# A change to a kernel

A Trainium2 kernel in raw Bass. Each change is traced through the code before it is run; then its result is given, and at the end why.

## The inputs

From the reference program:

~~~python
D_MODEL = 1024
BATCH = 1
SEQ = 512
DEPTH = 2
DEC_BATCH = 8
DEC_SEQ = 1
PAST_LEN = 1024
PAGE_SIZE = 128
N_A_LAYERS = DEPTH // 2
N_B_LAYERS = DEPTH - N_A_LAYERS
RET_HEADS = 4
RET_DK = D_MODEL // RET_HEADS
RET_DV = D_MODEL // RET_HEADS
RET_CHUNK = 128
MLA_HEADS = 8
QK_NOPE = D_MODEL // MLA_HEADS
QK_ROPE = 64
V_HEAD = D_MODEL // MLA_HEADS
Q_LORA = D_MODEL // 4
KV_LORA = D_MODEL // 4
MLA_BLOCK_Q = 128
MLA_SCALE = (QK_NOPE + QK_ROPE) ** -0.5
N_EXPERTS = 16
N_GROUPS = 4
EXPERTS_PER_GROUP = N_EXPERTS // N_GROUPS
TOP_K = 2
D_EXPERT = D_MODEL // 2
ROPE_THETA = 10000.0
EPS = 1e-6
NEG = -1e30
kernel_name = "yoco_retention_mla_grouped_moe_step"
~~~

The reference program's inputs, by name, type and shape:

~~~text
x_prompt: float32 [1, 512, 1024]
x_sample: float32 [8, 1, 1024]
c_prompt: float32 [1, 1024]
c_sample: float32 [8, 1024]
state_ret: float32 [1, 8, 4, 256, 256]
cache_ckv: float32 [80, 128, 256]
cache_kpe: float32 [80, 128, 64]
page_table: int32 [8, 8]
w_ada: float32 [2, 1024, 6144]
b_ada: float32 [2, 6144]
norm_mix_g: float32 [2, 1024]
norm_ffn_g: float32 [2, 1024]
ret_w_in: float32 [1, 1024, 4096]
ret_gn_g: float32 [1, 1024]
ret_w_out: float32 [1, 1024, 1024]
kv_w_ada: float32 [1024, 2048]
kv_b_ada: float32 [2048]
kv_norm_g: float32 [1024]
mla_w_dkv: float32 [1024, 320]
mla_kv_norm_g: float32 [256]
mla_w_uk: float32 [8, 128, 256]
mla_w_uv: float32 [8, 128, 256]
mla_w_dq: float32 [1, 1024, 256]
mla_q_norm_g: float32 [1, 256]
mla_w_uq: float32 [1, 256, 1536]
mla_w_o: float32 [1, 1024, 1024]
router_w: float32 [1024, 16]
router_bias: float32 [16]
moe_w_gate: float32 [2, 16, 1024, 512]
moe_w_up: float32 [2, 16, 1024, 512]
moe_w_down: float32 [2, 16, 512, 1024]
shared_w_gate: float32 [2, 1024, 512]
shared_w_up: float32 [2, 1024, 512]
shared_w_down: float32 [2, 512, 1024]
final_norm_g: float32 [1024]
~~~

## The kernel

This version passes the check below. Parts that the changes do not touch are left out, as marked.

~~~python
from contextlib import ExitStack
import numpy as np
import concourse.bass as bass
from concourse import mybir
F32 = mybir.dt.float32
I32 = mybir.dt.int32
ALU = mybir.AluOpType
ACT = mybir.ActivationFunctionType
AX = mybir.AxisListType
P = 128
D = 1024
DT = D // P
NP, NS = 512, 8
HALF, HP, HS = 260, 256, 4
T = NP + NS
PAST = 1024
RH, RD = 4, 256
MH, NOPE, ROPE, LAT = 8, 128, 64, 256
NE, NG, EG = 16, 4, 4
FE = 512
FT = FE // P
PAGE, NPAGE = 128, 8
MLA_SCALE = (NOPE + ROPE) ** -0.5
EPS = 1e-6
NSEQ = 1 + NS
ADA_UNITS = 28
# ... lines 27 to 32 stand in the diff
          ("iota8", 8), ("selq", 2 * P)]
AT, _at = {}, 0
for _n, _w in WIDTHS:
    AT[_n] = (_at, _w)
# ... lines 37 to 41 left out
def shape_tables():
# ... lines 43 to 49 left out
    put("ones", np.ones((P, P)))
    put("inv256", np.full((P, P), 1 / RD))
    put("tri", p[:, None] < p[None, :])
    g = 1 - np.exp2(-5.0 - np.arange(RH))
# ... lines 54 to 83 left out
def build(nc, A, O):
    ctx = ExitStack()
    with ctx:
# ... lines 87 to 92 left out
        hT = sb("hT", [P, DT, 2, HALF])
# ... lines 94 to 113 left out
        PS = ctx.enter_context(nc.psum_tensor("PS", [P, 8, 512], F32))
# ... lines 115 to 117 left out
        ident, ones, inv256, tri = cst("ident"), cst("ones"), cst("inv256"), cst("tri")
# ... lines 119 to 140 left out
        qT, kT = c1(2, T), c1(2, T)
# ... lines 142 to 164 left out
        shT = c2(FT, 2, HALF)
        R = {n: c2(5, NE) for n in "sc sel oh1 oh2 a b M pos slot t".split()}
# ... lines 167 to 170 left out
        cnt, ov, ova, ovb, dlt, base16 = (c2(NE) for _ in range(6))
# ... lines 172 to 181 left out
        uvT = c3(MH, 2, P)
# ... lines 183 to 198 left out
        olat = c4(2, NP)
# ... lines 200 to 212 left out
        orow = [Carve(arena[:, :], 0)(D), Carve(arena[:, :], D)(D)]
        h_dram = [nc.dram_tensor(f"h_rows{l}", (T, D), F32, kind="Internal").ap() for l in range(2)]
        y_dram = nc.dram_tensor("y_rows", (MAXBLK * P, D), F32, kind="Internal").ap()
# ... lines 216 to 219 left out
        group_done = sem("group_done")
# ... lines 221 to 226 left out
        q_ready, k_ready, km_ready, st_updated, o_ready, oc_ready, osq_ready, y_ready = (
            sem(n) for n in ("q_ready", "k_ready", "kmask_ready", "states_updated", "o_ready", "o_centered",
                             "o_squared", "y_ready"))
        st_out, ss_out = sem("state_p_out"), [sem(f"state_s_out{i}") for i in range(RH)]
        z_ready, z_out = sem("zeros_ready"), sem("zeros_out")
        outs_done = sem("latents_out")
        L = []
        for l in range(2):
            names = ("sc_zeroed logits_ready scores_ready mask_ready shT_ready route_ready tab_zero tab_zeroed scattered tab_in "
                     "th_done w_used ht_done hb_ready sg_ready hid_ready hidT_ready yout_ready "
                     "idxc_ready idxc_seen comb_ready loop_end").split()
            d = {n: sem(f"{n}_{l}") for n in names}
            for n, k in (("rows_out", 2), ("w_in", 6), ("gathered", 2), ("stored", 2), ("got", 4)):
                d[n] = [sem(f"{n}{i}_{l}") for i in range(k)]
            L.append(d)
        msq_ready, ckv_ready, kpe_ready, cq_ready = (
            sem(n) for n in ("latent_squares_ready", "ckv_ready", "kpe_ready", "cq_ready"))
# ... lines 244 to 252 left out
        def flat(g):
            return g.rearrange("p a b -> p (a b)")
# ... lines 255 to 266 left out
        def _(pe):
            def claim(name, who):
                n = len(group_who)
                group_no[name] = n
                if n >= 4:
                    w, c = group_who[n - 4]
                    pe.wait_ge(took[w], c)
                freed_by[who] += 1
                group_who.append((who, freed_by[who]))
                return pair(n)
            def taken(name):
                w, c = group_who[group_no[name]]
                pe.wait_ge(took[w], c)
            def load(name, parts):
                k = len(loads)
                load_no[name] = k
                slot = k % 6
                loads.append((name, slot, parts))
                slot_count[slot] += 16 * (len(parts) if parts else 2 * NPAGE)
                landed[name] = slot_count[slot]
                pe.wait_ge(slot_in[slot], slot_count[slot])
                return W[:, slot, :]
            def used(name):
                last_group[load_no[name]] = len(group_who)
            def mm(out, lhsT, rhs, start=True, stop=True):
                return pe.matmul(out, lhsT=lhsT, rhs=rhs, start=start, stop=stop)
            def project(name, who, lhs, rhs, m=P):
                g = claim(name, who)
                for a in range(2):
                    for k in range(len(lhs)):
                        if rhs is h_all:
                            need_h(k)
                        last = mm(g[0:m, a, 0:HALF], lhs[k], rhs[k][:, a, :], k == 0, k == len(lhs) - 1)
                last.then_inc(group_done, 1)
            def w3(w, t, n):
                return w[:, 0:t * n].rearrange("p (t n) -> p t n", t=t)
            ktile = lambda a: a.rearrange("(t p) n -> p t n", p=P)
# ... lines 304 to 347 left out
            g = flat(claim("cols", "dve"))
            pe.transpose(g[:, 0:N_BIAS], brows[0:N_BIAS, :], ident[0:N_BIAS, 0:N_BIAS])
            pe.transpose(g[:, N_BIAS:N_BIAS + N_GAIN], grows[0:N_GAIN, :], ident[0:N_GAIN, 0:N_GAIN])
            mm(g[:, 512:512 + NE], ones[0:1, :], rbrow[0:1, :]).then_inc(group_done, 1)
            pe.wait_ge(csilu_ready, 1)
            g = flat(claim("cs", "act"))
# ... lines 354 to 357 left out
            taken("cs")
# ... lines 359 to 361 left out
            for i in range(5):
                g = flat(claim(("x", i), "dve"))
                n = P if i < 4 else NS
                for t in range(DT):
                    last = pe.transpose(g[:, t * P:t * P + n], xrows[0:n, i, t * P:(t + 1) * P], ident[0:n, 0:n])
                last.then_inc(group_done, 1)
            fill(3)
# ... lines 369 to 386 stand in the diff
                        last = mm(g[:, i * RD:(i + 1) * RD], h_tile(k, i), w[:, k, 0:RD],
                                  k == 0, k == DT - 1)
                last.then_inc(group_done, 1)
                g = flat(claim(("vs", h), "act"))
                for k in range(DT):
                    last = mm(g[0:NS, 0:RD], h_tile(k, 4), w[:, k, 0:RD], k == 0, k == DT - 1)
                last.then_inc(group_done, 1)
                for t in range(2):
                    c = RD + t * P
                    project(("g", h, t), "act", [w[:, k, c:c + P] for k in range(DT)], h_all)
                used(("vg", h))
                fill()
                pe.wait_ge(k_ready, h + 1)
                g = flat(claim(("kt", h), "act"))
                for j in range(4):
                    for t in range(2):
                        last = pe.transpose(g[:, j * RD + t * P:j * RD + (t + 1) * P], kT[:, t, j * P:(j + 1) * P],
                                            ident)
                last.then_inc(group_done, 1)
                g = flat(claim(("ks", h), "dve"))
# ... lines 407 to 409 left out
                pe.wait_ge(q_ready, h + 1)
# ... lines 411 to 445 left out
                g = claim(("os", h), "act")
                for a in range(2):
                    for d in range(2):
                        for j in range(4):
                            b = 4 * a + j
                            last = mm(g[32 * j:32 * j + 32, a, 0:RD],
                                      qT[:, d, NP + b:NP + b + 1].broadcast_to([P, 32]), S[:, b, d, :],
                                      d == 0, d == 1)
                last.then_inc(group_done, 1)
                used(("S", h))
                fill()
                taken(("os", h))
                g = flat(claim(("ot", h), "dve"))
# ... lines 459 to 463 left out
                pe.wait_ge(o_ready, h + 1)
                project(("mu", h), "dve", [inv256] * 2, [two(oT[:, t, :]) for t in range(2)])
                fill()
# ... lines 467 to 472 stand in the diff
                for t in range(DT):
                    project(("y", h, t), "dve", [w[:, k, t * P:(t + 1) * P] for k in range(2)],
                            [yT[:, k, :, :] for k in range(2)])
                used(("wout", h))
            fill(ADA_UNITS)
            def moe(l):
                s = L[l]
# ... lines 480 to 482 left out
                for i in range(5):
                    g = flat(claim(("ht", l, i), "act"))
# ... lines 485 to 491 left out
                g = claim(("rt", l), "act")
                for k in range(DT):
                    j = k % 4
                    for a in range(2):
                        last = mm(g[32 * j:32 * j + 32, a, 0:HALF], rw[:, k, :], hT[:, k, a, :], k < 4, k >= 4)
                last.then_inc(group_done, 1)
                taken(("rt", l))
                g = flat(claim(("ru", l), "dve"))
# ... lines 500 to 503 left out
                last.then_inc(group_done, 1)
                w1 = w3(load(("wsg", l), [(lambda w: w3(w, DT, FE), ktile(A["shared_w_gate"][l]))]), DT, FE)
                w2 = w3(load(("wsu", l), [(lambda w: w3(w, DT, FE), ktile(A["shared_w_up"][l]))]), DT, FE)
# ... lines 507 to 525 stand in the diff
                base = len(loads) % 6
                s["base"] = base
                s["prior"] = len(loads)
                for w_, c_ in group_who[-4:]:
# ... lines 530 to 536 left out
                wd = [W[:, (base + 3 * u + 2) % 6, :].rearrange("p (t n) -> p t n", t=FT) for u in range(2)]
# ... lines 538 to 541 left out
                def up_or_gate(out, u, w, ks):
                    for k in ks:
                        last = mm(out, hbT[u][:, k, :], w[:, k, :], k == 0, k == DT - 1)
                    return last
                def block_of(b, u, nth, land, first=False, last_block=False):
# ... lines 547 to 549 left out
                    pe.wait_ge(s["w_in"][3 * u + 1], nth * 16 + 16)
# ... lines 551 to 553 left out
                    if not last_block:
                        pe.wait_ge(s["w_in"][3 * (1 - u)], land)
# ... lines 556 to 566 left out
                    pe.wait_ge(s["w_in"][3 * u + 2], nth * 16 + 16)
                    pe.wait_ge(s["hidT_ready"], b + 1)
                    if not first:
                        pe.wait_ge(s["yout_ready"], b)
                    for n in range(2):
                        for f in range(FT):
                            last = mm(psY[:, n, :], hidT[:, f, :], wd[u][:, f, n * 512:(n + 1) * 512],
                                      f == 0, f == FT - 1)
                    last.then_inc(s["w_used"], 1)
                pe.sem_inc(s["w_used"], 1)
                pe.wait_ge(s["gathered"][0], 16)
                turn_h(0)
                pe.wait_ge(s["w_in"][0], 16)
                pe.wait_ge(s["hb_ready"], 1)
                up_or_gate(psG, 0, wg[0], range(DT)).then_inc(s["w_used"], 1)
                block_of(0, 0, 0, 16, first=True)
                pe.wait_ge(s["route_ready"], 1)
                turns = pe.value_load(niter[0:1, 0:1], min_val=NE // 2 - 1, max_val=MAXBLK // 2 - 1)
                with pe.Fori(0, turns) as it:
                    block_of(it * 2 + 1, 1, it, it * 16 + 32)
# ... lines 587 to 592 stand in the diff
                    n = P if i < 4 else NS
                    for t in range(DT):
                        last = pe.transpose(g[:, t * P:t * P + n],
# ... lines 596 to 601 left out
            w = w3(load("dkv", [(lambda w: w3(w, DT, LAT + ROPE), ktile(A["mla_w_dkv"]))]), DT, LAT + ROPE)
            for t in range(2):
                project(("z", t), "act", [w[:, k, t * P:(t + 1) * P] for k in range(DT)], h_all)
            project("zk", "act", [w[:, k, LAT:LAT + ROPE] for k in range(DT)], h_all, ROPE)
            used("dkv")
            taken("zk")
            project("kr", "dve", [cst("rot")[0:ROPE, :]], [zk[0:ROPE, :, :]], ROPE)
            pe.wait_ge(msq_ready, 1)
            project("zss", "act", [ones] * 2, [msq[:, t, :, :] for t in range(2)])
# ... lines 611 to 623 left out
            w = w3(load("dq", [(lambda w: w3(w, DT, LAT), ktile(A["mla_w_dq"][0]))]), DT, LAT)
            for t in range(2):
                project(("cq", t), "act", [w[:, k, t * P:(t + 1) * P] for k in range(DT)], h_all)
            used("dq")
            w = w3(load("uv", [(lambda w: w3(w, MH, LAT), A["mla_w_uv"].rearrange("h v c -> v h c"))]), MH, LAT)
            for half in range(2):
                g = flat(claim(("uv", half), "act"))
# ... lines 631 to 634 left out
            used("uv")
            pe.wait_ge(msq_ready, 2)
            project("qss", "act", [ones] * 2, [msq[:, t, :, :] for t in range(2)])
            pe.wait_ge(cq_ready, 1)
            QW = NOPE + ROPE
# ... lines 640 to 654 stand in the diff
                for name, chunks in SCORES:
                    g = flat(claim((name, h), "act"))
                    for i, at in chunks:
                        o = g[:, at:at + (i + 1) * P]
                        for t in range(2):
# ... lines 660 to 667 stand in the diff
                    for i, at in chunks:
                        for j in range(i + 1):
# ... lines 670 to 675 stand in the diff
                    for j in range(4):
# ... lines 677 to 687 stand in the diff
                pages = {}
                for j in range(4):
                    b = 4 * q + j
                    pages[b] = w3(load(("pages", b), None), NPAGE, LAT + ROPE)
                    for t in range(3):
                        g = flat(claim(("kt3", b, t), "act" if t % 2 else "dve"))
# ... lines 694 to 697 left out
                    for t in range(3):
                        taken(("kt3", b, t))
                    g = flat(claim(("sp", b), "dve"))
                    for t in range(3):
                        m = P if t < 2 else ROPE
                        for c in range(4):
                            last = mm(g[32 * c:32 * c + 32, 0:256], qsl[0:m, t, b, :],
# ... lines 705 to 707 left out
                g = flat(claim(("sn", q), "dve"))
# ... lines 709 to 764 left out
        def _(act):
# ... lines 766 to 771 left out
            def grp(name):
                return group(act, "act", name)
            freed = took["act"]
            cp = lambda o, i, **k: act.activation(o, i, ACT.Copy, **k)
            act.dma_start(C[:, 0:FIRST], A["tables"][:, 0:FIRST]).then_inc(s_tab, 16)
            act.dma_start(crow[0:1, :], A["c_prompt"]).then_inc(s_c, 16)
            act.dma_start(crow[1:NSEQ, :], A["c_sample"]).then_inc(s_c, 16)
            rows = lambda a: a.rearrange("(t p) -> t p", p=P)
            act.dma_start(brows[0:96, :], A["b_ada"].rearrange("l (t p) -> (l t) p", p=P)).then_inc(s_rows, 16)
            act.dma_start(brows[96:112, :], rows(A["kv_b_ada"])).then_inc(s_rows, 16)
            act.dma_start(grows[G_MIX:G_FFN, :], A["norm_mix_g"].rearrange("l (t p) -> (l t) p", p=P)).then_inc(s_rows, 16)
            act.dma_start(grows[G_FFN:G_KV, :], A["norm_ffn_g"].rearrange("l (t p) -> (l t) p", p=P)).then_inc(s_rows, 16)
            act.dma_start(grows[G_KV:G_GN, :], rows(A["kv_norm_g"])).then_inc(s_rows, 16)
            act.dma_start(grows[G_GN:G_FIN, :], A["ret_gn_g"].rearrange("l (t p) -> (l t) p", p=P)).then_inc(s_rows, 16)
            act.dma_start(grows[G_FIN:G_CKV, :], rows(A["final_norm_g"])).then_inc(s_rows, 16)
            act.dma_start(grows[G_CKV:G_CQ, :], rows(A["mla_kv_norm_g"])).then_inc(s_rows, 16)
            act.dma_start(grows[G_CQ:N_GAIN, :], A["mla_q_norm_g"].rearrange("l (t p) -> (l t) p", p=P)).then_inc(s_rows, 16)
            act.dma_start(C[:, FIRST:CW], A["tables"][:, FIRST:CW]).then_inc(s_tab2, 16)
# ... lines 790 to 793 left out
            cp(csT[:, :, 0:NSEQ], g[:, 0:DT * NSEQ].rearrange("p (a b) -> p a b", a=DT)).then_inc(freed, 1)
            ada_next = [0]
            def fill(n=1):
                for _ in range(n):
                    u = ada_next[0]
                    ada_next[0] += 1
                    if u < ADA_UNITS:
                        g = flat(grp(("ada", u)))
                        cp(apart[:, u % 2, 0:512], g[:, 0:512]).then_inc(freed, 1)
            fill(5)
            def norm(k, x_need, shift):
                act.wait_ge(x_updated, x_need)
                for t in range(DT):
                    act.activation(hT[:, t, :, :], xT[:, t, :, :], ACT.Square, scale=D ** -0.5).then_inc(sq_ready, 1)
# ... lines 808 to 816 left out
            for h in range(RH):
                g = flat(grp(("v", h)))
                cp(vtok[:, 0:4, :].rearrange("p a b -> p (a b)"), g).then_inc(freed, 1)
                g = flat(grp(("vs", h)))
                act.activation(vtok[0:NS, 4, :], g[0:NS, 0:RD], ACT.Copy).then_inc(freed, 1)
# ... lines 822 to 834 left out
                else:
                    act.wait_ge(z_out, 16 * 2 * (MAXBLK - NE))
                cp(stout.rearrange("p a b -> p (a b)"), g[:, 0:2 * RD]).then_inc(freed, 1)
# ... lines 838 to 846 left out
                cp(osb, g[:, :, 0:RD]).then_inc(freed, 1)
                fill()
                act.wait_ge(oc_ready, h + 1)
                act.activation(sq.rearrange("p a b -> p (a b)"), oT.rearrange("p a b -> p (a b)"), ACT.Square,
                               scale=RD ** -0.5).then_inc(osq_ready, 1)
# ... lines 852 to 856 left out
            def moe(l, x_need):
                s = L[l]
                norm(1 + 3 * l, x_need, 48 * l + 24)
                for i in range(5):
# ... lines 861 to 864 left out
                    cp(ysb[i % 2][0:n, :], g[0:n, :]).then_inc(freed, 1)
# ... lines 866 to 869 left out
                cp(lg, xw(g)).then_inc(freed, 1)
                act.wait_ge(s["logits_ready"], 1)
                act.activation(R["sc"][:, 0:4, :], R["sc"][:, 0:4, :], ACT.Sigmoid)
                act.activation(R["sc"][0:NS, 4, :], R["sc"][0:NS, 4, :], ACT.Sigmoid).then_inc(s["scores_ready"], 1)
                for f in range(FT):
                    g = grp(("sg", l, f))
                    if f:
                        act.wait_ge(s["shT_ready"], f)
# ... lines 878 to 880 left out
                def copy_h(u, need):
                    act.wait_ge(s["th_done"], need)
                    cp(hbT[u].rearrange("p t n -> p (t n)"), psH).then_inc(s["hb_ready"], 1)
                def y_rows(u, nth, used):
                    act.wait_ge(s["w_used"], used)
                    if nth is not None:
                        act.wait_ge(s["stored"][u], nth * 16)
                    cp(ysb[u], psY).then_inc(s["yout_ready"], 1)
# ... lines 889 to 904 left out
                turns = act.value_load(niter[0:1, 0:1], min_val=NE // 2 - 1, max_val=MAXBLK // 2 - 1)
                with act.Fori(1, turns) as it:
                    block_of(it * 2 + 1, 1, it)
                    block_of(it * 2 + 2, 0, it)
                block_of(turns * 2 + 1, 1, turns, last_block=True)
                y_rows(1, turns, turns * 6 + 7)
                act.sem_inc(s["loop_end"], 1)
            moe(0, 5 + DT * RH)
            XN = 5 + DT * RH + DT + 5
            norm(2, XN, 96)
            for t in range(2):
                g = grp(("z", t))
                cp(zT[:, t, :, :], xw(g)).then_inc(freed, 1)
            g = grp("zk")
            cp(zk[0:ROPE, :, :], xw(g)[0:ROPE]).then_inc(freed, 1)
# ... lines 920 to 925 left out
            for i0 in (0, 2, 4):
                g = grp(("ct", i0))
                if i0 < 4:
                    cp(ctok[:, i0:i0 + 2, :], g[:, :, 0:LAT + ROPE]).then_inc(freed, 1)
                else:
                    cp(ctok[0:NS, 4, :], g[0:NS, 0, 0:LAT + ROPE]).then_inc(freed, 1)
# ... lines 932 to 938 left out
            for t in range(2):
                g = grp(("cq", t))
                cp(zT[:, t, :, :], xw(g)).then_inc(freed, 1)
# ... lines 942 to 945 left out
            for half in range(2):
                g = flat(grp(("uv", half)))
                cp(uvT[:, 4 * half:4 * half + 4, :, :].rearrange("p a b c -> p (a b c)"), g).then_inc(freed, 1)
            g = grp("qss")
            act.activation(rs[:, :, :], xw(g), ACT.Sqrt, bias=cst("eps")).then_inc(freed, 1)
            def query(h):
                g = grp(("qn", h))
                cp(qn, xw(g)).then_inc(freed, 1)
                g = grp(("qp", h))
# ... lines 955 to 960 stand in the diff
                for name, chunks in SCORES:
                    g = flat(grp((name, h)))
                    for i, at in chunks:
                        last = act.activation(pr_[:, TRI[i]:TRI[i + 1]], g[:, at:at + (i + 1) * P], ACT.Exp,
# ... lines 965 to 970 stand in the diff
                    g = flat(grp((name, h)))
                    for i, at in chunks:
# ... lines 973 to 980 stand in the diff
                    g = flat(grp(("kt3", b, 1)))
                    cp(KT[:, 1, :], g).then_inc(freed, 1)
                act.wait_ge(smx_ready, q + 1)
# ... lines 984 to 986 left out
                cp(PTs.rearrange("p a b -> p (a b)"), g).then_inc(freed, 1)
            g = flat(grp("ovs"))
            cp(hT[:, :, :, HP:HALF], g[:, 0:MH * NS].rearrange("p (h a b) -> p h a b", h=MH, a=2)).then_inc(freed, 1)
# ... lines 990 to 992 left out
            for i in range(5):
# ... lines 994 to 997 left out
                cp(orow[i % 2][0:n, :], g[0:n, :]).then_inc(freed, 1)
# ... lines 999 to 1003 left out
            act.wait_ge(st_out, 16 * RH)
# ... lines 1005 to 1007 left out
        def _(dve):
# ... lines 1009 to 1015 left out
            def grp(name):
                return group(dve, "dve", name)
# ... lines 1018 to 1025 left out
            def fill(n=1):
                for _ in range(n):
                    u = ada_next[0] - 1
                    ada_next[0] += 1
                    if 0 <= u < ADA_UNITS:
                        g = flat(grp(("at", u)))
                        part = g[:, 0:512].rearrange("p (c j r) -> p c r j", c=4, j=4)[:, :, 0:NSEQ, :]
# ... lines 1033 to 1035 left out
                        dve.tensor_reduce(out, part, AX.X, ALU.add).then_inc(freed, 1)
# ... lines 1037 to 1064 left out
            def residual(name, t, gate):
                g = grp(name)
                if t == 0:
                    mods_ready(gate + 7)
                    dve.wait_ge(x_updated, xup[0])
                link(tt(tmp8[:, t, :, :], xw(g)[:, :, HP:HALF], smp(mod[:, gate + t, 1:NSEQ]), ALU.mult))
                stt(xT[:, t, :, 0:HP], g[:, :, 0:HP], mod[:, gate + t, 0:1], xT[:, t, :, 0:HP],
                    ALU.mult, ALU.add).then_inc(freed, 1)
                tt(xT[:, t, :, HP:HALF], xT[:, t, :, HP:HALF], tmp8[:, t, :, :], ALU.add).then_inc(x_updated, 1)
                xup[0] += 1
# ... lines 1075 to 1079 left out
            dve.tensor_copy(rbias[:, :], g[:, 512:512 + NE]).then_inc(freed, 1)
            settled("cols")
            fill(2)
            for i in range(5):
# ... lines 1084 to 1088 left out
                else:
                    dve.tensor_copy(xT[:, :, :, HP:HALF], src.rearrange("p t (a b) -> p t a b", a=2)).then_inc(freed, 1)
                dve.wait_ge(freed, seen["dve"])
                dve.sem_inc(x_updated, 1)
# ... lines 1093 to 1095 left out
            def rotate(n, h, out, ready):
                if n == "k":
                    dve.wait_ge(q_ready, h + 1)
                elif h:
                    dve.wait_ge(k_ready, h)
                g0 = grp((n, h, 0))
                tt(rt[0], xw(g0), cosr, ALU.mult)
                tt(rt[2], xw(g0), sinr, ALU.mult).then_inc(freed, 1)
                g1 = grp((n, h, 1))
                tt(rt[1], xw(g1), sinr, ALU.mult)
                tt(rt[3], xw(g1), cosr, ALU.mult).then_inc(freed, 1)
                settled("rt")
                for t, (a, b, op) in enumerate(((0, 1, ALU.subtract), (2, 3, ALU.add))):
# ... lines 1109 to 1117 stand in the diff
                settled("ks")
                dve.wait_ge(k_ready, h + 1)
                tt(kmask[0:NS, :, :], wide(ks[0:NS, :].unsqueeze(1), [NS, NS, RD]),
                   wide(ident[0:NS, 0:NS].unsqueeze(2), [NS, NS, RD]), ALU.mult).then_inc(km_ready, 1)
# ... lines 1122 to 1140 left out
                dve.sem_inc(st_updated, 1)
# ... lines 1142 to 1144 left out
                ts(oT[:, :, NP:T], g[:, 0:512].rearrange("p (t b r) -> p t b r", t=2, r=32)[:, :, :, 0], RD ** -0.5,
                   None, ALU.mult).then_inc(freed, 1)
                settled("o")
                dve.sem_inc(o_ready, 1)
# ... lines 1149 to 1153 left out
                dve.sem_inc(oc_ready, 1)
# ... lines 1155 to 1162 left out
                for t in range(2):
                    gn = cols[:, N_BIAS + G_GN + 2 * h + t:N_BIAS + G_GN + 2 * h + t + 1]
                    stt(yT[:, t, :, 0:HP], two(oT[:, t, 0:NP]), gn, gT[:, t, :, 0:HP], ALU.mult, ALU.mult)
# ... lines 1166 to 1171 stand in the diff
            def route(l):
                s = L[l]
                v = lambda a: a.rearrange("p a b -> p (a b)")
                b16 = lambda a: wide(a.unsqueeze(1), [P, 5, NE])
                over = lambda a: wide(a.unsqueeze(2), [P, 5, NE])
                over4 = lambda a: wide(a.unsqueeze(2), [P, 5, NG])
                g = flat(grp(("ru", l)))
                part = g[:, 0:5 * P].rearrange("p (i j e) -> p i e j", i=5, j=4)[:, :, 0:NE, :]
                dve.tensor_reduce(R["sc"][:, 0:4, :], part[:, 0:4], AX.X, ALU.add)
                dve.tensor_reduce(R["sc"][0:NS, 4:5, :], part[0:NS, 4:5], AX.X, ALU.add).then_inc(freed, 1)
                settled("logits")
                dve.sem_inc(s["logits_ready"], 1)
                dve.wait_ge(s["scores_ready"], 1)
                link(tt(R["sel"], R["sc"], b16(rbias[:, :]), ALU.add))
                x = v(R["sel"]).rearrange("p (a b) -> p a b", b=2)
# ... lines 1187 to 1189 left out
                top1, m2, l2, gs, e4, c4_, ing, inb = (v(R4[n]) for n in "top1 m2 l2 gs e4 c4 ing inb".split())
# ... lines 1191 to 1214 left out
                tt(R["M"], R["M"], over(cst("valid")), ALU.mult).then_inc(s["mask_ready"], 1)
# ... lines 1216 to 1222 left out
            def place(l):
                s = L[l]
                v = lambda a: a.rearrange("p a b -> p (a b)")
                b16 = lambda a: wide(a.unsqueeze(1), [P, 5, NE])
                g = flat(grp(("cnt", l)))
                dve.tensor_copy(v(R["pos"]), g[:, 0:5 * NE])
                dve.tensor_copy(v(R["t"]), g[:, 512:512 + 5 * NE]).then_inc(freed, 1)
                settled("cnt")
                for i in range(1, 5):
                    link(tt(R["t"][:, i, :], R["t"][:, i, :], R["t"][:, i - 1, :], ALU.add))
                dve.tensor_copy(cnt, R["t"][:, 4, :])
                link(tt(R["pos"][:, 1:5, :], R["pos"][:, 1:5, :], R["t"][:, 0:4, :], ALU.add))
                link(ts(ov, cnt, float(MAIN), None, ALU.is_gt))
                for n in range(2, 5):
                    link(stt(ov, cnt, float(MAIN * n), ov, ALU.is_gt, ALU.add))
                a, b = ov, ova
                for st in (1, 2, 4, 8):
                    dve.tensor_copy(b[:, 0:st], a[:, 0:st])
                    link(tt(b[:, st:NE], a[:, st:NE], a[:, 0:NE - st], ALU.add))
                    a, b = b, (ovb if b is ova else ova)
                run = a
                tt(dlt, run, ov, ALU.subtract)
                link(ts(base16, cst("iota16"), float(P), None, ALU.mult))
                link(tt(dlt, dlt, cst("iota16"), ALU.subtract))
                link(ts(dlt, dlt, float(NE - 1), float(P), ALU.add, ALU.mult))
                link(ts(v(R["t"]), v(R["pos"]), float(MAIN), None, ALU.is_ge))
                link(tt(R["t"], R["t"], b16(dlt), ALU.mult))
                link(tt(R["slot"], R["pos"], b16(base16), ALU.add))
                link(tt(R["slot"], R["slot"], R["t"], ALU.add))
                for j, o in enumerate(("oh1", "oh2")):
                    link(tt(R["t"], R["slot"], R[o], ALU.mult))
                    link(dve.tensor_reduce(R5["m"], R["t"], AX.X, ALU.add))
                    link(dve.tensor_copy(didx[:, j, :], R5["m"]))
                link(tt(cmp8[0:1], wide(run[0:1].unsqueeze(1), [1, 8, NE]),
                        wide(cst("iota8")[0:1].unsqueeze(2), [1, 8, NE]), ALU.is_le))
                link(dve.tensor_reduce(nb8[0:1, :], cmp8[0:1], AX.X, ALU.add))
                ts(bex[0:1, NE:MAXBLK], nb8[0:1, :], float(NE - 1), None, ALU.min)
                dve.tensor_copy(bex[0:1, 0:NE], cst("iota16")[0:1, :])
                link(ts(nit[0:1, 0:1], run[0:1, NE - 1:NE], 0.0, float(NE // 2 - 1), ALU.is_gt, ALU.add))
                for n in (2, 4, 6):
                    link(stt(nit[0:1, 0:1], run[0:1, NE - 1:NE], float(n), nit[0:1, 0:1], ALU.is_gt, ALU.add))
                link(dve.tensor_copy(bexp[0:1, :], bex[0:1, :]))
                dve.tensor_copy(niter[0:1, 0:1], nit[0:1, 0:1]).then_inc(s["route_ready"], 1)
            def moe(l):
                s = L[l]
                if l == 0:
                    dve.wait_ge(z_out, 16 * 2 * (MAXBLK - NE))
                    dve.wait_ge(st_out, 16 * RH)
                dve.memset(v_sc := R["sc"].rearrange("p a b -> p (a b)"), 0.5).then_inc(s["sc_zeroed"], 1)
# ... lines 1272 to 1274 left out
                for f in range(FT):
                    g = grp(("su", l, f))
                    act_took(("sg", l, f))
# ... lines 1278 to 1286 stand in the diff
                def block_of(b):
                    dve.wait_ge(s["sg_ready"], b + 1)
                    dve.wait_ge(s["w_used"], b * 3 + 3)
# ... lines 1290 to 1295 left out
                turns = dve.value_load(niter[0:1, 0:1], min_val=NE // 2 - 1, max_val=MAXBLK // 2 - 1)
                with dve.Fori(0, turns) as it:
                    block_of(it * 2 + 1)
# ... lines 1299 to 1304 stand in the diff
                    ga, gb = (hblk[0], hblk[1]) if i % 2 == 0 else (ysb[0], ysb[1])
                    dve.wait_ge(s["got"][2 * (i % 2)], 16 * (i // 2 + 1))
                    dve.wait_ge(s["got"][2 * (i % 2) + 1], 16 * (i // 2 + 1))
                    out = hbT[i % 2].rearrange("p t n -> p (t n)")
                    link(ts(out[0:n, :], ga[0:n, :], R5["w1"][0:n, i:i + 1], None, ALU.mult))
                    stt(out[0:n, :], gb[0:n, :], R5["w2"][0:n, i:i + 1], out[0:n, :],
                        ALU.mult, ALU.add).then_inc(s["comb_ready"], 1)
# ... lines 1312 to 1314 left out
            def add_back(l, i, gate):
# ... lines 1316 to 1328 left out
                dve.sem_inc(x_updated, 1)
# ... lines 1330 to 1354 left out
            def query(h):
                for t in range(2):
                    g = grp(("ql", h, t))
                    dve.tensor_copy(two(ql[:, t, 0:NP]), g[:, :, 0:HP])
                    last = dve.tensor_copy(smp(qsl[:, t, :, h]), g[:, :, HP:HALF])
                    last.then_inc(freed, 1)
                settled("ql")
                dve.sem_inc(ql_ready, 1)
                g = grp(("qr", h))
                tt(qt[0][0:ROPE], xw(g)[0:ROPE], sinm[0:ROPE], ALU.mult).then_inc(freed, 1)
                link(tt(qt[1][0:ROPE], qpr[0:ROPE], cosm[0:ROPE], ALU.mult))
                settled("qr")
                tt(two(qpe[0:ROPE, 0:NP]), qt[1][0:ROPE, :, 0:HP], qt[0][0:ROPE, :, 0:HP], ALU.add)
                tt(smp(qsl[0:ROPE, 2, :, h]), qt[1][0:ROPE, :, HP:HALF], qt[0][0:ROPE, :, HP:HALF],
                   ALU.add).then_inc(qpe_ready, 1)
            query(0)
            for h in range(MH):
# ... lines 1372 to 1393 left out
                dve.tensor_copy(olat, g).then_inc(freed, 1)
            for q in range(2):
# ... lines 1396 to 1425 left out
                dve.sem_inc(olr_ready, 1)
# ... lines 1427 to 1436 left out
        def _(pool):
            def moe(l):
# ... lines 1439 to 1455 left out
                def gather(b, u, nth):
                    pool.tensor_copy(idxc[:, u:u + 1], idx[:, b:b + 1] if isinstance(b, int) else
                                     idx[:, bass.ds(b, 1)]).then_inc(s["idxc_ready"], 1)
                    pool.wait_ge(s["idxc_ready"], nth)
                    pool.sem_inc(s["idxc_seen"], 1)
# ... lines 1461 to 1463 left out
                def store(b, u, need):
                    pool.wait_ge(s["yout_ready"], need)
# ... lines 1466 to 1470 left out
                turns = pool.value_load(niter[0:1, 0:1], min_val=NE // 2 - 1, max_val=MAXBLK // 2 - 1)
# ... lines 1472 to 1480 left out
                for u in range(2):
                    pool.wait_ge(s["gathered"][u], turns * 16 + 32)
                    pool.wait_ge(s["stored"][u], turns * 16 + 16)
                pool.wait_ge(s["th_done"], turns * 2 + 2)
                pool.sem_inc(s["idxc_seen"], 1)
                for i in range(5):
                    n = P if i < 4 else NS
                    dst = (hblk[0], hblk[1]) if i % 2 == 0 else (ysb[0], ysb[1])
                    if i >= 2:
                        pool.wait_ge(s["comb_ready"], i - 1)
# ... lines 1491 to 1500 left out
            pool.wait_ge(z_out, 16 * 2 * (MAXBLK - NE))
# ... lines 1502 to 1504 left out
        def _(sp):
            sp.dma_start(rbrow[0:1, :], A["router_bias"].rearrange("(a e) -> a e", a=1)).then_inc(s_rb, 16)
            sp.dma_start(ptab[0:1, :], A["page_table"].rearrange("(x a) b -> x (a b)", x=1)).then_inc(s_pt, 16)
            def experts(l):
# ... lines 1509 to 1511 left out
                def fetch(e, u, j):
                    w = W[:, (base + 3 * u + j) % 6, :].rearrange("p (t n) -> p t n", n=(FE, FE, D)[j])
                    src = srcs[j][e] if isinstance(e, int) else srcs[j][bass.ds(e, 1)].rearrange("a k n -> (a k) n")
                    sp.dma_start(w, src.rearrange("(t p) n -> p t n", p=P)).then_inc(s["w_in"][3 * u + j], 16)
                for e, j in ((0, 0), (0, 1), (1, 0), (0, 2), (1, 1)):
                    free_slot(s["prior"] + 3 * e + j)
                    fetch(e, e, j)
                free_slot(s["prior"] + 5)
                sp.wait_ge(s["route_ready"], 1)
                turns = sp.value_load(niter[0:1, 0:1], min_val=NE // 2 - 1, max_val=MAXBLK // 2 - 1)
                def expert_of(b):
                    return sp.value_load(bexp[0:1, bass.ds(b, 1)], min_val=0, max_val=NE - 1)
                sp.wait_ge(s["w_used"], 2)
                with sp.Fori(0, turns) as it:
                    for u in range(2):
                        b = it * 2 + (2 + u)
                        before, e = expert_of(b - 1), expert_of(b)
                        sp.wait_ge(s["w_used"], b * 3 - 5)
                        fetch(e, u, 0)
                        sp.wait_ge(s["w_used"], b * 3 - 4)
                        fetch(before, 1 - u, 2)
                        sp.wait_ge(s["w_used"], b * 3 - 3)
# ... lines 1534 to 1541 stand in the diff
                name = loads[k - 6][0]
                sp.wait_ge(group_done, last_group[k - 6])
                if name[0] == "S":
                    sp.wait_ge(ss_out[name[1]], 32)
            expert_floor = [0]
            done_moe = 0
            for k, (name, slot, parts) in enumerate(loads):
                if done_moe < 2 and k == L[done_moe]["prior"]:
                    experts(done_moe)
# ... lines 1551 to 1556 stand in the diff
                    sp.dma_start(xrows[:, 0:4, :], A["x_prompt"][0].rearrange("(i p) d -> p i d", p=P)).then_inc(s_x, 16)
                    sp.dma_start(xrows[0:NS, 4, :], A["x_sample"].rearrange("b a d -> (b a) d")).then_inc(s_x, 16)
                if k == 6:
                    sp.wait_ge(rw_zeroed, 1)
                    sp.dma_start(rw[:, :, 0:NE], A["router_w"].rearrange("(t p) e -> p t e", p=P)).then_inc(s_rw, 16)
                w = W[:, slot, :]
                if parts is not None:
                    for dst, src in parts:
                        sp.dma_start(dst(w), src).then_inc(slot_in[slot], 16)
                else:
                    b = name[1]
                    pg_view = w[:, 0:NPAGE * (LAT + ROPE)]
                    if b == 0:
                        sp.wait_ge(s_pt, 16)
                    with sp.Fori(0, NPAGE) as pg:
                        page = sp.value_load(ptab[0:1, bass.ds(pg + b * NPAGE, 1)], min_val=0,
                                             max_val=A["cache_ckv"].shape[0] - 1)
                        sp.dma_start(pg_view[:, bass.ds(pg * (LAT + ROPE), LAT)],
                                     A["cache_ckv"][bass.ds(page, 1)].rearrange("a p c -> p (a c)")
                                     ).then_inc(slot_in[slot], 16)
                        sp.dma_start(pg_view[:, bass.ds(pg * (LAT + ROPE) + LAT, ROPE)],
# ... lines 1578 to 1604 left out
~~~

## The check

Each version is built for the chip and then run in the instruction-level simulator with its race detector on. The run must end, and the outputs must be finite and agree with the reference within bounds. A version can fail by a data race, a semaphore race, a deadlock, NaN or inf, wrong values, a read of memory that it has not written, or a refusal by the build. The simulator fills memory that was never written with NaN and refuses most reads of bytes that still belong to an earlier tile.

## Change 1, to the kernel above

~~~diff
--- before.py
+++ after.py
@@ -27,6 +27,7 @@
 MAXBLK = NE + 2 * T // P
 TABLE = MAXBLK + 2
 MAIN = P
+CNT_AFTER = 0
 WIDTHS = [("ident", P), ("ones", P), ("eps", 1), ("inv256", P), ("tri", P), ("decay", RH * NP), ("kdec", RH * 4),
           ("cosr", 2 * HALF), ("sinr", 2 * HALF), ("cosm", 2 * HALF), ("sinm", 2 * HALF), ("rot", ROPE),
           ("causal", P), ("rev16", NE), ("iota16", NE), ("rev4", NG), ("valid", 5), ("tokid", 5),
@@ -369,18 +370,20 @@
             norm_sum(0)
             wait_h(0)
             pe.wait_ge(s_tab2, 16)
-            for h in range(RH):
-                w_in = A["ret_w_in"][0]
-                cut = lambda part: ktile(w_in[:, part * D + h * RD:part * D + (h + 1) * RD])
-                halves = lambda a, b: [(lambda w: w3(w, DT, 512)[:, :, 0:RD], cut(a)),
-                                       (lambda w: w3(w, DT, 512)[:, :, RD:512], cut(b))]
-                w = w3(load(("qk", h), halves(0, 1)), DT, 512)
+            def w_heads(h, a, b):
+                cut = lambda part: ktile(A["ret_w_in"][0][:, part * D + h * RD:part * D + (h + 1) * RD])
+                return [(lambda w: w3(w, DT, 512)[:, :, 0:RD], cut(a)),
+                        (lambda w: w3(w, DT, 512)[:, :, RD:512], cut(b))]
+            def project_qk(h):
+                w = w3(load(("qk", h), w_heads(h, 0, 1)), DT, 512)
                 for j, n in enumerate("qk"):
                     for t in range(2):
                         c = j * RD + t * P
                         project((n, h, t), "dve", [w[:, k, c:c + P] for k in range(DT)], h_all)
                 used(("qk", h))
-                w = w3(load(("vg", h), halves(2, 3)), DT, 512)
+            project_qk(0)
+            for h in range(RH):
+                w = w3(load(("vg", h), w_heads(h, 2, 3)), DT, 512)
                 g = flat(claim(("v", h), "act"))
                 for i in range(4):
                     for k in range(DT):
@@ -467,6 +470,8 @@
                 pe.wait_ge(osq_ready, h + 1)
                 project(("var", h), "act", [ones] * 2, [two(sq[:, t, :]) for t in range(2)])
                 fill()
+                if h + 1 < RH:
+                    project_qk(h + 1)
                 w = load(("wout", h), [(lambda w: w3(w, 2, D), ktile(A["ret_w_out"][0][h * RD:(h + 1) * RD]))])
                 w = w3(w, 2, D)
                 pe.wait_ge(y_ready, h + 1)
@@ -507,19 +512,14 @@
                 for f in range(FT):
                     project(("sg", l, f), "act", [w1[:, k, f * P:(f + 1) * P] for k in range(DT)], h_all)
                     project(("su", l, f), "dve", [w2[:, k, f * P:(f + 1) * P] for k in range(DT)], h_all)
+                    if f == CNT_AFTER:
+                        pe.wait_ge(s["mask_ready"], 1)
+                        g = flat(claim(("cnt", l), "dve"))
+                        M = R["M"].rearrange("p a b -> p (a b)")
+                        mm(g[:, 0:5 * NE], tri, M)
+                        mm(g[:, 512:512 + 5 * NE], ones, M).then_inc(group_done, 1)
                 used(("wsg", l))
                 used(("wsu", l))
-                pe.wait_ge(s["mask_ready"], 1)
-                g = flat(claim(("cnt", l), "dve"))
-                M = R["M"].rearrange("p a b -> p (a b)")
-                mm(g[:, 0:5 * NE], tri, M)
-                mm(g[:, 512:512 + 5 * NE], ones, M).then_inc(group_done, 1)
-                w = w3(load(("wsd", l), [(lambda w: w3(w, FT, D), ktile(A["shared_w_down"][l]))]), FT, D)
-                pe.wait_ge(s["shT_ready"], FT)
-                for t in range(DT):
-                    project(("sd", l, t), "dve", [w[:, k, t * P:(t + 1) * P] for k in range(FT)],
-                            [shT[:, k, :, :] for k in range(FT)])
-                used(("wsd", l))
                 pe.wait_ge(s["tab_in"], 16)
                 g = flat(claim(("ix", l), "dve"))
                 pe.transpose(g[:, 0:TABLE], tabr[0:TABLE, :], ident[0:TABLE, 0:TABLE]).then_inc(group_done, 1)
@@ -587,6 +587,12 @@
                     block_of(it * 2 + 2, 0, it + 1, it * 16 + 32)
                 block_of(turns * 2 + 1, 1, turns, None, last_block=True)
                 pe.wait_ge(s["loop_end"], 1)
+                w = w3(load(("wsd", l), [(lambda w: w3(w, FT, D), ktile(A["shared_w_down"][l]))]), FT, D)
+                pe.wait_ge(s["shT_ready"], FT)
+                for t in range(DT):
+                    project(("sd", l, t), "dve", [w[:, k, t * P:(t + 1) * P] for k in range(FT)],
+                            [shT[:, k, :, :] for k in range(FT)])
+                used(("wsd", l))
                 for i in range(5):
                     pe.wait_ge(s["comb_ready"], i + 1)
                     g = flat(claim(("cb", l, i), "dve"))
@@ -640,15 +646,23 @@
             wq = w3(load("uq", [(lambda w: w3(w, 2, MH * QW), ktile(A["mla_w_uq"][0]))]), 2, MH * QW)
             wk = w3(load("uk", [(lambda w: w3(w, MH, LAT), A["mla_w_uk"].rearrange("h n c -> n h c"))]), MH, LAT)
             cq_all = [cqT[:, k, :, :] for k in range(2)]
-            def query(h):
+            def query_cols(h):
                 project(("qn", h), "act", [wq[:, k, h * QW:h * QW + NOPE] for k in range(2)], cq_all)
                 project(("qp", h), "act", [wq[:, k, h * QW + NOPE:(h + 1) * QW] for k in range(2)], cq_all, ROPE)
                 taken(("qn", h))
                 for t in range(2):
                     project(("ql", h, t), "dve", [wk[:, h, t * P:(t + 1) * P]], [qn])
+            def query_rotary(h):
                 taken(("qp", h))
                 project(("qr", h), "dve", [cst("rot")[0:ROPE, :]], [qpr[0:ROPE, :, :]], ROPE)
-            query(0)
+            def values(h):
+                taken(("ol", h))
+                g = claim(("ov", h), "act")
+                for t in range(2):
+                    last = mm(g[:, 0, :], uvT[:, h, t, :], olat[:, t, :], t == 0, t == 1)
+                last.then_inc(group_done, 1)
+            query_cols(0)
+            query_rotary(0)
             for h in range(MH):
                 pe.wait_ge(ql_ready, h + 1)
                 pe.wait_ge(qpe_ready, h + 1)
@@ -660,8 +674,10 @@
                             mm(o, ql[:, t, i * P:(i + 1) * P], ckvT[:, t, 0:(i + 1) * P], t == 0, False)
                         last = mm(o, qpe[0:ROPE, i * P:(i + 1) * P], kpeT[0:ROPE, 0:(i + 1) * P], False, True)
                     last.then_inc(group_done, 1)
+                if h:
+                    values(h - 1)
                 if h + 1 < MH:
-                    query(h + 1)
+                    query_cols(h + 1)
                 pe.wait_ge(p_ready, h + 1)
                 for name, chunks in TURNS:
                     g = flat(claim((name, h), "act"))
@@ -670,6 +686,8 @@
                             last = pe.transpose(g[:, at + j * P:at + (j + 1) * P], pr_[:, TRI[i] + j * P:TRI[i] + (j + 1) * P],
                                                 ident)
                     last.then_inc(group_done, 1)
+                if h + 1 < MH:
+                    query_rotary(h + 1)
                 taken(("ptb", h))
                 g = claim(("ol", h), "dve")
                 for t in range(2):
@@ -677,11 +695,7 @@
                         last = mm(g[:, t, j * P:NP], ctok[:, j, t * P:(t + 1) * P], PTm[:, j, j * P:NP],
                                   j == 0, j == 3)
                 last.then_inc(group_done, 1)
-                taken(("ol", h))
-                g = claim(("ov", h), "act")
-                for t in range(2):
-                    last = mm(g[:, 0, :], uvT[:, h, t, :], olat[:, t, :], t == 0, t == 1)
-                last.then_inc(group_done, 1)
+            values(MH - 1)
             used("uq")
             used("uk")
             for q in range(2):
@@ -955,6 +969,9 @@
                 if h:
                     act.wait_ge(qpe_ready, h)
                 cp(qpr[0:ROPE, :, :], xw(g)[0:ROPE]).then_inc(freed, 1)
+            def values(h):
+                g = grp(("ov", h))
+                cp(hT[:, h, :, 0:HP], g[:, 0, :].rearrange("p (a b) -> p a b", a=2)).then_inc(freed, 1)
             query(0)
             for h in range(MH):
                 act.wait_ge(mx_ready, h + 1)
@@ -965,6 +982,8 @@
                                               scale=MLA_SCALE, bias=mcol[:, 4 + i:5 + i],
                                               accum_out=mcol[:, 8 + i:9 + i])
                     last.then_inc(freed, 1)
+                if h:
+                    values(h - 1)
                 if h + 1 < MH:
                     query(h + 1)
                 for name, chunks in TURNS:
@@ -973,8 +992,7 @@
                         last = cp(PTm[:, 0:i + 1, i * P:(i + 1) * P],
                                   g[:, at:at + (i + 1) * P].rearrange("p (a b) -> p a b", a=i + 1))
                     last.then_inc(freed, 1)
-                g = grp(("ov", h))
-                cp(hT[:, h, :, 0:HP], g[:, 0, :].rearrange("p (a b) -> p a b", a=2)).then_inc(freed, 1)
+            values(MH - 1)
             for q in range(2):
                 for j in range(4):
                     b = 4 * q + j
@@ -1109,9 +1127,9 @@
                     tt(two(out[:, t, 0:NP]), rt[a][:, :, 0:HP], rt[b][:, :, 0:HP], op)
                     last = tt(two(out[:, t, NP:T]), rt[a][:, :, HP:HALF], rt[b][:, :, HP:HALF], op)
                 last.then_inc(ready, 1)
+            rotate("q", 0, qT, q_ready)
+            rotate("k", 0, kT, k_ready)
             for h in range(RH):
-                rotate("q", h, qT, q_ready)
-                rotate("k", h, kT, k_ready)
                 fill()
                 g = flat(grp(("ks", h)))
                 dve.tensor_copy(ks[0:NS, :], g[0:NS, 0:RD]).then_inc(freed, 1)
@@ -1166,6 +1184,9 @@
                     last = stt(yT[:, t, :, HP:HALF], two(oT[:, t, NP:T]), gn, gT[:, t, :, HP:HALF],
                                ALU.mult, ALU.mult)
                 last.then_inc(y_ready, 1)
+                if h + 1 < RH:
+                    rotate("q", h + 1, qT, q_ready)
+                    rotate("k", h + 1, kT, k_ready)
                 for t in range(DT):
                     residual(("y", h, t), t, 16)
             fill(ADA_UNITS)
@@ -1278,9 +1299,8 @@
                     tt(shT[:, f, :, :], xw(g), sgs, ALU.mult).then_inc(freed, 1)
                     settled("sh")
                     dve.sem_inc(s["shT_ready"], 1)
-                place(l)
-                for t in range(DT):
-                    residual(("sd", l, t), t, 48 * l + 40)
+                    if f == CNT_AFTER:
+                        place(l)
                 g = flat(grp(("ix", l)))
                 dve.tensor_copy(idx[:, :], g[:, 0:TABLE]).then_inc(freed, 1)
                 psX = PS[:, 4, :]
@@ -1299,6 +1319,8 @@
                     block_of(it * 2 + 2)
                 block_of(turns * 2 + 1)
                 dve.wait_ge(s["w_used"], turns * 6 + 7)
+                for t in range(DT):
+                    residual(("sd", l, t), t, 48 * l + 40)
                 gate = 48 * l + 40
                 for i in range(5):
                     n = P if i < 4 else NS
@@ -1534,8 +1556,6 @@
                         fetch(e, u, 1)
                 sp.wait_ge(s["w_used"], turns * 6 + 2)
                 fetch(expert_of(turns * 2 + 1), 1, 2)
-                if l == 0:
-                    sp.wait_ge(s["comb_ready"], 3)
             def free_slot(k):
                 if k < 6 or (k - 6) < expert_floor[0]:
                     return
@@ -1551,6 +1571,8 @@
                     done_moe += 1
                     expert_floor[0] = k
                 free_slot(k)
+                if k == L[0]["prior"] + 1:
+                    sp.wait_ge(L[0]["comb_ready"], 3)
                 if k == 0:
                     sp.wait_ge(s_rows, 16 * 9)
                 if k == 1:
~~~

### Trace

1. The diff in order.
- `CNT_AFTER = 0`: build-time constant.
- PE retention: `project_qk(0)` is hoisted and `project_qk(h + 1)` comes after `var` and its fill. Load order and group order change; qT and kT are consumers' buffers.
- PE moe: `cnt` moves after f=0. `wsd` and the eight `sd` projections move after the expert loop. `s["base"]` and `s["prior"]` fall by one load.
- PE MLA: `query` is split into `query_cols` and `query_rotary`; `ov` of h-1 runs in head h.
- Act MLA: `values(h - 1)` after the scores.
- DVE: `rotate` for h+1 runs before the `y` residuals; `place` follows f=0; `sd` residuals follow the loop.
- SP: the `comb_ready` wait leaves `experts(0)` and stands at `k == prior + 1`.

2. Retention group order. PE claims q0 q1 k0 k1 (dve), v, vs, g, fill, kt, ks, ..., ot, mu, fill, var, fill, then q0 q1 k0 k1 of h+1, then y0..y7. DVE runs rotate q/k(0), fill, ks, ..., `last.then_inc(y_ready, 1)`, rotate q/k(h+1), residuals. The DVE fill matching the PE fill after `var` cannot sit between `y_ready` and the residuals in the old code, since those lines adjoin. It therefore precedes the new rotate, and the orders agree. The Act order has no q/k groups and does not move.

3. Can the four pair slots lock there? The claim for y0 waits for q0 of h+1, four groups back. PE first waits `y_ready >= h+1`, which DVE raises before the rotate that frees q0. The claims q0..k1 wait on groups up to the fill, which Act and DVE free without needing y. At h=0 and h=2 this holds alike; at h=3 no projection is issued. No cycle.

4. Does rotate(h+1) overwrite qT or kT under PE? PE reads them for kt, ks, the scores and os, all before `ot` and `mu`. DVE has passed the `ot` and `mu` groups before `y_ready`, and the Trainium skill's TensorE page states that matmuls complete in program order. The reads are finished. rotate("q", h+1) waits `k_ready >= h+1`, which covers reuse of the `rt` scratch. Whether `rt` shares bytes with yT is in left-out carve lines.

5. Retention loads become qk0, vg0, S0, qk1, wout0, vg1 and so on, apart from unprinted ones. SP walks `loads` in the recorded order, and `free_slot(k)` reads `last_group[k - 6]` and `name[0] == "S"` by name. Each of these loads is used up within at most one later load, so no slot waits on a future PE load.

6. Shared experts. PE claims sg0, su0, cnt, sg1, su1, ..., ix. DVE takes su0, runs `place`, then su1. The orders match. `mask_ready` comes from `route`, which needs ru and `scores_ready`; Act issues the sigmoid before sg0. Act's sg1 waits `shT_ready >= 1`, raised before `place`. No cycle. `R["M"]` is complete at `mask_ready`.

7. Before the loop PE waits on `group_who[-4:]`, now su2 or sg3, su3, ix and the like: four consecutive groups, covering all four pairs. That holds by count.

8. Slot of `wsd`: is it free when SP issues it? k = prior, slot base, which is expert gate slot u=0. `free_slot(k)` returns at once since k-6 < floor. The counts of `w_used`: initial 1, gate0 2, up0 3, gate1 4, down0 5, up1 6, gate2 7, down1 8. So gate b is 3b+1 for b≥1 and up b is 3b+3. The last block is B=2·turns+1; the last gate in slot base is block 2·turns, at count 6·turns+1. `experts` ends with `sp.wait_ge(s["w_used"], turns * 6 + 2)`. With turns=7, 43 against a wait of 44. The read is over before the DMA.

9. The next load, prior+1, takes slot base+1, whose last up read is count 6·turns+3, not covered by 6·turns+2. The moved `sp.wait_ge(L[0]["comb_ready"], 3)` stands before its DMA. DVE raises `comb_ready` only after `w_used >= turns * 6 + 7`, so slots base+1..base+5 are free. Load prior+6 waits for `last_group[prior]`, which is wsd.

10. Does that wait lock? comb_ready 3 needs the sd residuals, which need PE's sd, which needs wsd, issued at k=prior before the wait. It closes. Layer 1 has `wsd` at its prior and no visible load after it.

11. Layer 1 changes how `experts(1)` is reached: `wsd` now makes `k == L[1]["prior"]` true inside the loop. Formerly, if nothing was loaded after moe(1), the call came from left-out lines after the loop. If that call is unconditional it would run twice; the printed guard `done_moe < 2` suggests a matching test. Lines 1578 to 1604 are left out, so this stays a risk.

12. PSUM after the loop. sd0 now claims directly after `loop_end`. Act raises that after copying psY. PE itself waited `hidT_ready` for the last block, which follows the DVE reads, and `hb_ready` followed the psH copy. Act's psG read feeds `sg_ready`, on which DVE's hid depends. No bank still has a reader.

13. DVE takes sd0..sd7, then cb; PE claims in that order. In `residual`, t=0 waits `x_updated`, and the following combine does `link(ts(...))` before add_back, so xT writes are settled as before. The total XN is unchanged, so `norm(2, XN, 96)` sees everything. shT must survive the expert loop; R5 weights from nearby carves do, but whether expert buffers overlay shT is in left-out lines.

14. MLA. Act order: scores, ov(h-1), qn, qp, TURNS, matching PE. At h=0 there is no ov; at h=7 there is no query, and ov(7) ends the loop. olat: PE reads olat of h-1 before ol(h), and DVE rewrites it only after ol(h) is done; `taken(("ol", h))` guards the read. PTm: Act's TURNS(h) write follows its ov(h-1) group, which follows ol(h-1) on PE, so the old reads are over.

15. ql, qpe: DVE overwrites them after the ql and qr groups, which follow the scores reads. qpr: Act waits `qpe_ready >= h+1` inside query(h+1), before the qpr copy, already raised for head h. PE issues qr(h+1) after TURNS, which follows `pe.wait_ge(p_ready, h + 1)`. Would DVE wait for qr before raising p_ready? Its head body is left out. Act copies qn after the exponentials, so handling probabilities before query(h+1) is the natural DVE order, and that order has no cycle. The opposite order would lock.

16. Weighing: the printed counts all close. The riskiest new access is the wsd DMA into the gate slot, closed by `sp.wait_ge(s["w_used"], turns * 6 + 2)`. What remains is unseen: the SP tail, the DVE head order and the arena aliases. None is shown to fail, so a pass is forecast.

Verdict before the run: it passes the check (chance of passing: 75 in 100).

### Result

The version failed with a data race.

~~~text
PsumBankConflict: PSUM bank conflict (core 0): PE WRITE(PS) and the earlier Activation READ(PS) both use PSUM bank 5, partitions 0-31, and nothing orders them: the earlier instruction is Activation instruction #203 and engine PE is only synchronized with Activation instructions through #202.
Prior Instruction I-4780 : ACT Activation wait:S[stored1_0]>=R[Activation_tmp_4770] out=[dt.float32@arena_set+5120:[[11450, 128], [1, 1024]]] in=[dt.float32@PS_set+2560:[[4096, 128], [1, 1024]], 0, 1, 0] func=ActivationFunctionType.Copy  update:S[yout_ready_0]++1
Current Instruction I-2255 :  PE Matmult out=[dt.float32@PS_set+2560:[[4096, 128], [1, 260]]] in=[dt.float32@arena_set+7940:[[11450, 128], [1, 260]], dt.float32@wring_set+16384:[[24576, 128], [1, 128]]] start_tensor_calc=True stop_tensor_calc=False tile_size=(128, 128) tile_position=(0, 0) 
~~~

## Trying a fix

The message sets Activation #203, the copy `cp(ysb[u], psY)` that raises `yout_ready_0`, against PE's write to bank 5. PE's rhs in the arena and its weights at slot 4 of the ring fit `sd` tile 0, half `a` = 1, first `k`. PE is synchronized through #202 only. Act issues `y_rows(1, turns, turns * 6 + 7)` and then `act.sem_inc(s["loop_end"], 1)`. That increment is the sequencer's own and does not wait for the copy, so step 12 misread it. The change set the fault off by moving `sd` directly behind `loop_end`; before, `comb_ready` stood between. A repair must make PE wait for the copy's completion. Blocks 0 to `turns * 2 + 1` give `yout_ready` a final count of `turns * 2 + 2`. Waiting on PE beside `loop_end` guards every post-loop group in both layers.

~~~diff
--- before.py
+++ after.py
@@ -588,4 +588,5 @@
                 block_of(turns * 2 + 1, 1, turns, None, last_block=True)
                 pe.wait_ge(s["loop_end"], 1)
+                pe.wait_ge(s["yout_ready"], turns * 2 + 2)
                 w = w3(load(("wsd", l), [(lambda w: w3(w, FT, D), ktile(A["shared_w_down"][l]))]), FT, D)
                 pe.wait_ge(s["shT_ready"], FT)
~~~

The increment rides on the copy itself, so count `turns * 2 + 2` proves that the last read of `psY` is over before `sd` writes banks 5 and 6. The copy needs only `w_used` and `stored`, both raised without the post-loop work, so no cycle arises. The remaining risk is what the first fault hid: aliases of `shT`, the SP tail reaching `experts(1)` twice, and the DVE head order in the MLA part. These unseen lines keep the chance below certainty. Chance of passing: 77 in 100.

The patched version passed the check.

The run confirms that completion of the last `psY` copy was the missing order, and that the unseen parts feared in the forecast raise no fault there; the patched version was not run on a chip. Act's `y_rows` calls before the last one stand in left-out lines; the count `turns * 2 + 2` agrees with PE's printed `pe.wait_ge(s["yout_ready"], b)`, which expects one increment for each block before `b`. The patch cures the fault and keeps the change whole. In layer 0 it gives up only a possible overlap of that copy with the bank 4 half of sd0. The `loop_end` wait beside it is now redundant.

## Why change 1 failed

The rule that decides the case is the one on the Trainium skill's PSUM page: semaphore operations are sequencer instructions, which wait only until earlier instructions are dispatched. An increment attached to the engine instruction fires on completion. Before the change, `comb_ready` protected these lines, reaching back through `got` and Pool's `stored` waits to `yout_ready`.

A chip is exposed too: the same page says that a PE write and a ScalarE read in one bank and quadrant at the same time raise `PSUM_COLLISION`, and the reader mostly gets wrong data. That overlap was not run.

The trace in hindsight. Step 12 went wrong: "Act raises that after copying psY." It took issue order for completion order. The printed code shows the difference: the copy carries `.then_inc(s["yout_ready"], 1)`, whereas `loop_end` comes from a bare `sem_inc`. The step also did not ask what had made the bare increment harmless before; the `comb_ready` wait, which now comes after `sd`, was printed in the same hunk.

The weighing in step 16 falls with it: "What remains is unseen" is false, since the bare `sem_inc` stood in printed lines. It also named the weight DMA as the riskiest access.

The recount of `w_used` in steps 8 and 9 holds: the final down projection brings it to 6·turns+7, since the last block issues no next gate. Step 11's doubt about a second call of `experts(1)` led to no failure in the patched version.

To carry over. When writes are moved up to directly follow a cross-engine wait, check that the semaphore's increment proves that the last reader has completed. An increment attached to that reader does so, and so does a `sem_inc` behind a wait for the reader's completion; a bare `sem_inc` behind the reader does not. Look also for a later wait that had been giving the real protection.
